# A change to a kernel

A Trainium2 kernel in raw Bass. Each change is traced through the code before it is run; then its result is given, and at the end why.

## The inputs

From the reference program:

~~~python
D_MODEL = 1024
BATCH = 1
SEQ = 512
DEPTH = 1
HEAD_DIM = 64
N_SB_HEADS = 8
N_FOX_HEADS = 8
SB_WIDTH = N_SB_HEADS * HEAD_DIM
FOX_WIDTH = N_FOX_HEADS * HEAD_DIM
MIX_WIDTH = SB_WIDTH + FOX_WIDTH
IN_WIDTH = 3 * SB_WIDTH + 3 * FOX_WIDTH + N_FOX_HEADS
D_FF = 2816
BLOCK_Q = 128
N_MOD = 9
EPS = 1e-6
CHUNK = 64
N_META = 16
Q_BLOCK = 128
GLA_HEADS = 4
GLA_DK = 64
GLA_DV = 128
GLA_GATE_RANK = 16
GLA_TAU = 16.0
GLA_QK = GLA_HEADS * GLA_DK
GLA_VW = GLA_HEADS * GLA_DV
MLA_HEADS = 4
MLA_Q_RANK = 256
MLA_KV_RANK = 128
MLA_NOPE = 128
MLA_ROPE = 64
MLA_V = 128
MLA_OUT = MLA_HEADS * MLA_V
ROPE_BASE = 10000.0
D_MIX = GLA_VW + MLA_OUT
IN_WIDTHS = (GLA_QK, GLA_QK, GLA_VW, GLA_VW, GLA_GATE_RANK, MLA_Q_RANK, MLA_KV_RANK, MLA_ROPE)
D_IN = sum(IN_WIDTHS)
N_GROUPS = 8
EXPERTS_PER_GROUP = 8
N_EXPERTS = N_GROUPS * EXPERTS_PER_GROUP
TOP_K = 2
D_EXPERT = 512
MOE_BLOCK = 128
_drawn_inputs = setup_inputs
def setup_inputs(seed=0):
    out = dict(first_inputs(seed))
    for name, value in second_inputs(seed + 1).items():
        if name != "x":
            out[name + "_2"] = value
    return out
def setup_inputs(seed=0):
    import zlib
    import numpy as np
    out = dict(_drawn_inputs(seed))
    spreads = {}
    factors = {'g_ffn1': 4.005,
     'g_mix': 2.908,
     'g_q': 6.484,
     'g_k': 7.056,
     'g_ffn2': 4.01,
     'mix_norm_2': 3.181,
     'gla_b_a_2': 2.67,
     'gla_out_norm_2': 4.666,
     'mla_q_norm_2': 8.0,
     'mla_kv_norm_2': 8.0,
     'ffn_norm_2': 2.772,
     'router_group_b_2': 6.252,
     'router_expert_b_2': 21.369,
     'final_norm_2': 7.98}
    for name, (base, spread) in spreads.items():
        noise = np.random.default_rng([zlib.crc32(name.encode()), seed]).standard_normal(out[name].shape)
        drawn = base * np.exp(spread * noise) if base else spread * noise
        out[name] = jnp.asarray(drawn.astype(out[name].dtype))
    for name, factor in factors.items():
        out[name] = (out[name] * factor).astype(out[name].dtype)
    return out
~~~

## The kernel

This version passes the check below. Parts that the changes do not touch are left out, as marked.

~~~python
from contextlib import ExitStack
import numpy as np
import concourse.bass as bass
from concourse import mybir
ALU = mybir.AluOpType
ACT = mybir.ActivationFunctionType
F32 = mybir.dt.float32
I32 = mybir.dt.int32
U32 = mybir.dt.uint32
AX_X = mybir.AxisListType.X
P = 128
D = 1024
KC = D // P
SEQ = 512
META = 16
TOK = SEQ + META
FF = 2816
FC = FF // P
EPS = 1e-6
HD = 64
N_SLOT = 6
SLOT = 4096
TILE_AT = [0, 128, 384, 768]
TRI = 1280
OFF_DIAG = [(i, k) for i in range(4) for k in range(i)]
BLOCK_AT = {(i, i): i for i in range(4)}
BLOCK_AT.update({ik: 4 + n for n, ik in enumerate(OFF_DIAG)})
COLS = {}
def _cols():
    at = 0
    for name, n in (("c", 8), ("b_mod", 72), ("g_ffn1", 8), ("g_mix", 8), ("g_ffn2", 8), ("mix_norm_2", 8),
                    ("gla_out_norm_2", 4), ("mla_q_norm_2", 2), ("mla_kv_norm_2", 1), ("gla_b_a_2", 2),
                    ("g_q", 4), ("g_k", 4)):
        COLS[name] = (at, n)
        at += n
    return at
N_COLS = _cols()
LAST_LEFT = 10
GH = 4
CHUNK = 64
N_CHUNK = SEQ // CHUNK
ROPE = 64
NOPE = 128
MLA_SCALE = (NOPE + ROPE) ** -0.5
D_IN2 = 2000
NG, NE = 8, 64
DE = 512
CAP = 64
N_ASG = 2 * SEQ
MAX_BLOCKS = NE + (N_ASG - NE) // CAP
MAX_PAIRS = (MAX_BLOCKS + 1) // 2
TAB = 2 * MAX_PAIRS + 4
FAR = 8192.0
NT = SEQ // P
CONST = {}
def constant_tables():
    p = np.arange(P)[:, None]
    j = np.arange(P)[None, :]
    parts = [("ident", (p == j) * 1.0),
             ("ones", np.ones((P, P))),
             ("head_ones", (p // HD == j // HD) * 1.0),
             ("after", (p > j) * -1e30 * 0 + (j > p) * -1e30),
             ("strict_t", (p < j) * 1.0)]
# ... lines 64 to 71 left out
    parts.append(("chunk_causal", ((p <= j) & (p // CHUNK == j // CHUNK)) * 1.0))
    freq = (np.float32(10000.0) ** (-np.arange(0, ROPE, 2, dtype=np.float32) / np.float32(ROPE))).astype(np.float32)
    angle = (np.arange(TOK, dtype=np.float32)[:, None] * freq[None, :]).astype(np.float32).T
    rows = np.zeros((P, TOK), np.float32)
    rows[0:ROPE] = np.concatenate([np.cos(angle), np.cos(angle)], axis=0)
    parts.append(("rope_cos", rows))
    rows = np.zeros((P, TOK), np.float32)
    rows[0:ROPE] = np.concatenate([-np.sin(angle), np.sin(angle)], axis=0)
    parts.append(("rope_sin", rows))
    parts.append(("iota8", np.broadcast_to(np.arange(8.0), (P, 8))))
    parts.append(("block_first", np.broadcast_to(np.arange(0.0, CAP * (TAB + 1), CAP), (P, TAB + 1))))
    parts.append(("block_no", p * 1.0))
    parts.append(("iota_cap", np.broadcast_to(np.arange(float(CAP)), (P, CAP))))
    asg = 2 * (np.arange(NT)[None, :, None] * P + np.arange(P)[:, None, None]) + np.arange(2)[None, None, :] + 1
    parts.append(("asg1", asg.reshape(P, 2 * NT) * 1.0))
    parts.append(("tok1", ((asg - 1) // 2 + 1).reshape(P, 2 * NT) * 1.0))
    at = 0
    for name, t in parts:
        CONST[name] = (at, t.shape[1])
        at += t.shape[1]
    return np.ascontiguousarray(np.concatenate([t for _, t in parts], axis=1).astype(np.float32))
CONST_ARRAY = constant_tables()
class Uses:
    def __init__(self):
        self.filled = [0] * N_SLOT
        self.freed = [1] * N_SLOT
    def take(self, s, dmas, times=1):
        before = (self.filled[s], self.freed[s])
        self.filled[s] += 16 * dmas * times
        self.freed[s] += times
        return before
def build(nc, a, out):
    ctx = ExitStack()
    with ctx:
        def sb(name, shape, dt=F32):
            return ctx.enter_context(nc.sbuf_tensor(name, shape, dt))
        def sem(name):
            return ctx.enter_context(nc.semaphore(name))
        ring = [sb(f"slot{s}", [P, SLOT]) for s in range(N_SLOT)]
# ... lines 111 to 121 left out
        ps = ctx.enter_context(nc.psum_tensor("ps", [P, 8, 512], F32))
        def const(name):
            at, n = CONST[name]
            return cst[:, at:at + n]
        def col(name, j=None):
            at, n = COLS[name]
            return cols[:, at:at + n] if j is None else cols[:, at + j:at + j + 1]
        ident, ones = const("ident"), const("ones")
# ... lines 130 to 132 left out
        gate = [small[:, 40 + 8 * r:48 + 8 * r] for r in range(3)]
        eps_col = sb("eps_col", [P, 1])
        def part(at, n):
            return big[:, at:at + n]
# ... lines 137 to 141 left out
        PT = part(1536 + 2 * TRI, TRI).rearrange("p (b q) -> p b q", q=P)
        oT = part(5376, 4096).rearrange("p (c t) -> p c t", c=8)
        FL = big[:, 9472:9984]
        FR = big[:, 9984:10496]
# ... lines 146 to 154 left out
        filled = [sem(f"filled{s}") for s in range(N_SLOT)]
        freed = [sem(f"freed{s}") for s in range(N_SLOT)]
        s_phase = [sem(f"phase_done{n}") for n in range(LAST_LEFT + 2)]
        s_vec = sem("vector_step")
# ... lines 159 to 231 left out
        PB = [tmp[:, j, :] for j in range(2)]
# ... lines 233 to 260 left out
        u_dram = nc.dram_tensor("normed_tokens", (SEQ, D), F32, kind="Internal").ap()
        y_dram = nc.dram_tensor("expert_rows", (N_ASG, D), F32, kind="Internal").ap()
# ... lines 263 to 266 left out
        def scratch(*shape):
            n = 1
            for m in shape:
                n *= m
            ap = rb[:, at[0]:at[0] + n]
            at[0] += n
            if len(shape) == 1:
                return ap
            names = "abcd"[:len(shape)]
            return ap.rearrange("p (" + " ".join(names) + ") -> p " + " ".join(names),
                                **{c: m for c, m in zip(names[1:], shape[1:])})
# ... lines 278 to 284 left out
        slot = scratch(NT, NE)
        cnt, nblk, blk_end = (scratch(NE) for _ in range(3))
        pos = scratch(NT, 2)
        t2 = scratch(2 * NT)
        expert_col = scratch(1)
# ... lines 290 to 337 left out
        s_lg = sem("logits_done")
# ... lines 339 to 343 left out
        s_be = sem("block_expert_ready")
# ... lines 345 to 351 left out
        s_mg = sem("expert_gate_done")
        s_mu = sem("expert_up_done")
        s_my = sem("expert_down_done")
# ... lines 355 to 369 left out
        def w2(n):
            return ring[2 + n][:, 0:KC * ITEMS2[n][1]].rearrange("p (k n) -> p k n", k=KC)
        UNITS = [(0, 0, P, False, gq[:, 0]), (0, P, P, False, gq[:, 1]), (0, 2 * P, P, True, gk[:, 0]), (0, 3 * P, P, True, gk[:, 1]),
# ... lines 373 to 377 left out
        GATE_PAIRS = {11: 0, 13: 2}
        TILE0 = [0] + [META + P * t for t in range(NT)]
        TILEN = [META] + [P] * NT
        def halves(ap):
            return ap.rearrange("p (b n) -> p b n", b=2)
        def unit_psum(n):
            b = 2 * (n % 4)
            _, _, m, wide, _ = UNITS[n]
            return ps[0:m, b:b + 2, 0:TOK // 2] if wide else ps[0:m, b, :]
        def unit_dst(n):
            return halves(UNITS[n][4]) if UNITS[n][3] else UNITS[n][4]
        spare = sb("spare", [1, 4])
        def mla_z(un):
            t = un % NT
            at = 1024 * (un % 2) + 512
            return flat[:, at - META:at + P * (t + 1)]
        PH = {}
        def phase_end(eng, n):
            eng.drain().then_inc(s_phase[min(n, LAST_LEFT + 1)], 1)
            eng.wait_ge(s_phase[min(n, LAST_LEFT + 1)], 4 * max(1, n - LAST_LEFT))
        def phase_left(eng, n):
            eng.drain().then_inc(s_phase[n], 1)
        HALVES = {0: [(META, SEQ)], 1: [(META, SEQ)], 2: [(META, SEQ)], 3: [(0, TOK // 2), (TOK // 2, TOK // 2)]}
        w_mod = a["w_mod"][0].rearrange("(k p) n -> p k n", p=P)
# ... lines 402 to 404 left out
        DOWN_ITEMS = [(f0, min(8, FC - f0)) for f0 in range(0, FC, 8)]
        N_GU = FC // 2
        def gu_view(s):
            return ring[s][:, :].rearrange("p (g k n) -> p g k n", g=2, k=KC)
        def down_slot(ps_, n):
            return 3 + n
        MOD_FIRST = 4
        MOD_LAST = (0, 1, 2)
# ... lines 413 to 418 left out
        def _(sp):
            u = Uses()
            sp.dma_start(cst[:, :], a["const"]).then_inc(s_in, 16)
            sp.dma_start(cols[:, :], a["cols"]).then_inc(s_in, 16)
            sp.dma_start(bf[:, :], a["b_f"].rearrange("a h -> h a")).then_inc(s_in, 16)
# ... lines 424 to 427 left out
            def refill(s, k):
                if isinstance(k, int) and k == 0:
                    return
                sp.wait_ge(freed[s], k)
            def mod_item(s, k, item):
                sp.wait_ge(freed[s], k)
                sp.dma_start(ring[s][:, :].rearrange("p (k n) -> p k n", k=KC),
                             w_mod[:, :, bass.ds(item * 512, 512)]).then_inc(filled[s], 16)
            for s in range(MOD_FIRST):
                mod_item(s, u.take(s, 1)[1], s)
            def ffn(r):
# ... lines 439 to 441 left out
                def gate_up(s, k, item):
                    sp.wait_ge(freed[s], k)
                    for g, w in enumerate((wg, wu)):
                        sp.dma_start(gu_view(s)[:, g], w[:, :, bass.ds(item * 256, 256)]).then_inc(filled[s], 16)
                base = [u.take(s, 2, N_GU // 2)[1] for s in range(2)]
                base2 = u.take(2, 1, N_GU)[1] if r == 0 else 0
# ... lines 448 to 455 left out
                for half in range(2):
                    for n, (f0, nf) in enumerate(DOWN_ITEMS):
                        s = down_slot(half, n)
                        sp.wait_ge(freed[s], u.take(s, 1)[1])
                        sp.dma_start(ring[s][:, 0:nf * 512].rearrange("p (f n) -> p f n", f=nf),
                                     wd[:, f0:f0 + nf, half * 512:half * 512 + 512]).then_inc(filled[s], 16)
# ... lines 462 to 464 left out
            def pairs(s, at):
                k = u.take(s, 3, 4)[1]
                view = ring[s][:, 0:KC * 384].rearrange("p (k w n) -> p k w n", k=KC, w=3)
                with sp.Fori(0, 4) as i:
                    sp.wait_ge(freed[s], i + k)
                    for w in range(3):
                        sp.dma_start(view[:, :, w], w_in[:, :, bass.ds(at + w * 512 + i * P, P)]).then_inc(filled[s], 16)
            ffn(0)
            pairs(2, 0)
            pairs(3, 1536)
            for n, s in enumerate((4, 5)):
                sp.wait_ge(freed[s], u.take(s, 1)[1])
                sp.dma_start(ring[s][:, :].rearrange("p (f n) -> p f n", f=4), w_o[:, 4 * n:4 * n + 4, :])\
                    .then_inc(filled[s], 16)
            ffn(1)
            for n, (c0, w) in enumerate(ITEMS2):
                sp.wait_ge(freed[2 + n], u.take(2 + n, 1)[1])
                sp.dma_start(w2(n), w_in2[:, :, c0:c0 + w]).then_inc(filled[2 + n], 16)
            sp.wait_ge(freed[2], u.take(2, 3)[1])
            sp.dma_start(w_a2, a["gla_w_a2_2"][0]).then_inc(filled[2], 16)
            sp.dma_start(w_qb, a["mla_w_qb_2"][0].rearrange("(k p) n -> p k n", p=P)).then_inc(filled[2], 16)
            sp.dma_start(w_kvb, a["mla_w_kvb_2"][0]).then_inc(filled[2], 16)
            for n, s in enumerate((4, 5)):
                sp.wait_ge(freed[s], u.take(s, 1)[1])
                sp.dma_start(ring[s][:, :].rearrange("p (f n) -> p f n", f=4), w_out2[:, 4 * n:4 * n + 4, :])\
                    .then_inc(filled[s], 16)
            sp.wait_ge(freed[3], u.take(3, 3)[1])
            sp.dma_start(wr[:, :, 0:NG], a["router_group_w_2"][0].rearrange("(k p) n -> p k n", p=P)).then_inc(filled[3], 16)
            sp.dma_start(wr[:, :, NG:], a["router_expert_w_2"][0].rearrange("(k p) n -> p k n", p=P)).then_inc(filled[3], 16)
            sp.dma_start(bias_row, a["router_bias"].to_broadcast([P, NG + NE])).then_inc(filled[3], 16)
            sp.wait_ge(s_mo, GH * NT)
            sp.dma_start(gain_row, a["ffn_norm_2"].to_broadcast([P, D])).then_inc(s_row, 16)
            for t in range(NT):
                sp.wait_ge(s_un, t + 1)
                sp.dma_start(u_dram[t * P:(t + 1) * P, :], u2[:, t, :]).then_inc(s_ud, 16)
            sp.wait_ge(s_ud, 16 * NT)
            k01 = [u.take(s, 0)[1] for s in (0, 1)]
            first = [u.take(s, 1)[1] for s in range(N_SLOT)]
            for s in range(N_SLOT):
                sp.wait_ge(freed[s], first[s])
            sp.wait_ge(s_bet, 2)
            n_pairs = sp.value_load(pairs_ix[0:1, 0:1], min_val=2, max_val=MAX_PAIRS)
            experts = [[a[f"expert_w_{n}_2"][0].rearrange("e (p k) n -> e p (k n)", p=P) for n in ("gate", "up")],
                       a["expert_w_down_2"][0].rearrange("e (f p) n -> e p f n", p=P)]
            with sp.Fori(0, n_pairs) as i:
                for j in range(2):
                    e = sp.value_load(expert_ix[0:1, bass.ds(i * 2 + j, 1)], min_val=0, max_val=NE - 1)
                    for n, done in enumerate((s_mg, s_mu)):
                        sp.wait_ge(done, i * 2 + (j + 1))
                        sp.dma_start(ring[3 * j + n][:, :], experts[0][n][bass.ds(e, 1)].rearrange("e p n -> (e p) n"))\
                            .then_inc(filled[3 * j + n], 16)
                    sp.wait_ge(s_my, i * 2 + (j + 1))
                    sp.dma_start(ring[3 * j + 2][:, :].rearrange("p (f n) -> p f n", f=4),
                                 experts[1][bass.ds(e, 1)].rearrange("e p f n -> (e p) f n")).then_inc(filled[3 * j + 2], 16)
            sp.wait_ge(s_phase[LAST_LEFT + 1], 4 * (21 - LAST_LEFT))
            rows = y_dram.rearrange("(t p k) d -> t p k d", p=P, k=2)
            for t in range(NT):
                sp.dma_start(y2[t], rows[t]).then_inc(s_y2[t], 16)
                if t == 0:
                    sp.dma_start(gain_row, a["final_norm_2"].to_broadcast([P, D])).then_inc(s_row, 16)
            for t in range(NT):
                sp.wait_ge(s_fin, t + 1)
                sp.dma_start(out[0, t * P:(t + 1) * P, :], h2[:, t, :]).then_inc(s_out, 16)
            sp.wait_ge(s_out, 16 * NT)
        @block.tensor
        def _(pe):
            u = Uses()
            mm = nc.tensor.matmul
            for s in range(4):
                pe.drain().then_inc(freed[s], 1)
            pe.wait_ge(s_in, 64)
            pe.wait_ge(s_x, 32)
# ... lines 537 to 546 left out
            for s in (4, 5):
                pe.drain().then_inc(freed[s], 1)
            phase_end(pe, 1)
            def norm_sum(r, n):
                pe.wait_ge(s_sq, KC * r + n + 1)
                for b, (t0, w) in enumerate(HALVES[r]):
                    last = mm(ps[:, b, 0:w], ones, tmp[:, n % 2, t0:t0 + w], start=(n == 0), stop=(n == KC - 1))
                last.then_inc(s_ss, 1)
            pe.wait_ge(s_cact, 1)
            for s in range(MOD_FIRST):
                pe.wait_ge(filled[s], u.take(s, 1)[0] + 16)
                w = ring[s][:, :].rearrange("p (k n) -> p k n", k=KC)
                for k in range(KC):
                    last = mm(ps[0:1, 1 + s, :], c_act[:, k:k + 1], w[:, k, :], start=(k == 0), stop=(k == KC - 1))
                last.then_inc(freed[s], 1)
                for n in range(3 * s, min(3 * s + 3, KC)):
                    norm_sum(0, n)
            pe.drain().then_inc(s_mod, 1)
            pe.wait_ge(s_mrow, 1)
            for m in range(4 * MOD_FIRST):
                last = nc.tensor.transpose(ps[:, 6, m:m + 1], mod_row[:, m * P:(m + 1) * P], ident[0:1, 0:1])
            last.then_inc(s_mod, 1)
            pe.drain().then_inc(s_msum, 1)
            def mod_sum(src, at):
                for j in range(4):
                    last = mm(ps[:, 4, bass.ds(at + j, 1)], src[:, j * P:(j + 1) * P], ones[:, 0:1], start=True, stop=True)
                last.then_inc(s_msum, 1)
            def norm(r):
                for n in range(KC):
                    norm_sum(r, n)
            def ffn(r):
                def gate_up(s, have, n0):
                    pe.wait_ge(filled[s], have)
                    w = gu_view(s)
                    for j in range(2):
# ... lines 582 to 589 left out
                        last.then_inc(s_gu, 1)
                    pe.drain().then_inc(freed[s], 1)
                base = [u.take(s, 2, N_GU // 2)[0] for s in range(2)]
                if r == 0:
# ... lines 594 to 606 left out
                for half in range(2):
                    bank = 4 if half == 0 else 0
                    for n, (f0, nf) in enumerate(DOWN_ITEMS):
                        s = down_slot(half, n)
                        pe.wait_ge(filled[s], u.take(s, 1)[0] + 16)
                        w = ring[s][:, 0:nf * 512].rearrange("p (f n) -> p f n", f=nf)
                        for f in range(nf):
                            for d in range(4):
                                last = mm(ps[:, bank + d, :], w[:, f, d * P:(d + 1) * P], aT[:, f0 + f, :],
                                          start=(f0 + f == 0), stop=(f0 + f == FC - 1))
                        pe.drain().then_inc(freed[s], 1)
                    pe.drain().then_inc(s_dn, 1)
                    if r == 0 and half == 0:
                        for s in MOD_LAST:
# ... lines 621 to 626 left out
            def qk_projection(s, have, i, fox, heads):
# ... lines 628 to 635 left out
                if fox:
                    pe.wait_ge(s_qc, i + 5)
                    pe.wait_ge(s_qsq, 2 * i + 1)
                    mm(ps[:, 7, :], const("head_ones"), buf1[:, 0:512], start=True, stop=True).then_inc(s_qss, 1)
            def pair(s, have, i, fox, after):
                w = ring[s][:, 0:KC * 384].rearrange("p (k w n) -> p k w n", k=KC, w=3)
# ... lines 642 to 731 left out
            for n, (it, c0, m, wide, _) in enumerate(UNITS):
                if it != item:
                    if item >= 0:
                        pe.drain().then_inc(freed[2 + item], 1)
                    item = it
                    pe.wait_ge(filled[2 + it], u.take(2 + it, 1)[0] + 16)
                if n >= 4:
                    pe.wait_ge(s_p2c[n % 2], (n - 4) // 2 + 1)
# ... lines 740 to 752 left out
                last.then_inc(s_p2, 1)
            pe.drain().then_inc(freed[5], 1)
            phase_end(pe, 11)
            pe.wait_ge(filled[2], u.take(2, 3)[0] + 48)
            for p in range(2):
                for g in range(2):
# ... lines 759 to 783 left out
            def gla_scores(h):
                p, lo = h // 2, h % 2 * HD
                for b in range(NT):
                    last = mm(ps[:, 0, b * P:(b + 1) * P], km[lo:lo + HD, p, META + b * P:META + (b + 1) * P],
                              gq[lo:lo + HD, p, b * P:(b + 1) * P], start=True, stop=True)
                last.then_inc(s_at2, 1)
            gla_scores(0)
            for h in range(GH):
# ... lines 792 to 805 left out
                pe.wait_ge(s_gsq, h + 1)
                mm(ps[:, 2, :], ones, osq, start=True, stop=True).then_inc(s_gss, 1)
            phase_end(pe, 13)
            NU = 0
# ... lines 810 to 831 left out
            def scores(un):
                h, t = un // NT, un % NT
                b = 2 * (un % 2)
                q0 = t * P
                for first, (lhs, rhs) in enumerate(((qn[:, h, q0:q0 + P], kn[:, h, :]), (qr[:, h, q0:q0 + P], kr[0:ROPE, :]))):
                    mm(ps[:, b, 512 - META:512], lhs, rhs[:, 0:META], start=(first == 0), stop=(first == 1))
                    last = mm(ps[:, b + 1, 0:P * (t + 1)], lhs, rhs[:, META:META + P * (t + 1)], start=(first == 0), stop=(first == 1))
                last.then_inc(s_mz, 1)
# ... lines 840 to 850 left out
                    pe.wait_ge(s_me, un + 1)
                    scores(un + 2)
                pe.wait_ge(s_mtc, 5 + un + 1)
                if un >= 2:
                    pe.wait_ge(s_mo, un - 1)
                dst = ps[:, 6 + un % 2, 0:P]
                mm(dst, mv[0:META, 0, h * P:(h + 1) * P], mPT[0:META, 0, :], start=True, stop=False)
                for b in range(t + 1):
                    last = mm(dst, mv[:, 1 + b, h * P:(h + 1) * P], mPT[:, 1 + b, :], start=False, stop=(b == t))
                last.then_inc(s_mpv, 1)
            phase_end(pe, 15)
            u.take(0, 0), u.take(1, 0)
            pe.drain().then_inc(freed[2], 1)
            for n, s in enumerate((4, 5)):
                pe.wait_ge(filled[s], u.take(s, 1)[0] + 16)
            wo = [ring[s][:, :].rearrange("p (f n) -> p f n", f=4) for s in (4, 5)]
            for t in range(NT):
                b = 4 * (t % 2)
                if t >= 2:
                    pe.wait_ge(s_h2, t - 1)
                for k in range(KC):
                    last = nc.tensor.transpose(ps[:, b + k // 4, (k % 4) * P:(k % 4 + 1) * P],
                                               xT[:, k, META + t * P:META + (t + 1) * P], ident)
                last.then_inc(s_xr, 1)
                for g in range(2):
# ... lines 876 to 879 left out
            for s in (4, 5):
                pe.drain().then_inc(freed[s], 1)
            phase_end(pe, 16)
            for k in range(KC):
                if k == 0:
                    pe.wait_ge(s_un, NT)
                for t in range(NT):
                    last = nc.tensor.transpose(ps[:, k, t * P:(t + 1) * P], u2[:, t, k * P:(k + 1) * P], ident)
                last.then_inc(s_ut, 1)
            pe.wait_ge(s_utc, KC)
            pe.wait_ge(filled[3], u.take(3, 3)[0] + 48)
            for t in range(NT):
                for k in range(KC):
                    last = mm(ps[:, 0, t * 72:(t + 1) * 72], uT[:, k, t * P:(t + 1) * P], wr[:, k, :],
                              start=(k == 0), stop=(k == KC - 1))
            last.then_inc(s_lg, 1)
            for s in (0, 1, 3):
                pe.drain().then_inc(freed[s], 1)
            pe.wait_ge(s_M, 1)
            for t in [NT] + list(range(NT)):
                for q in range(min(t + 1, NT)):
                    last = mm(ps[:, 1 if t < NT else 5, t % NT * NE:(t % NT + 1) * NE], const("strict_t") if q == t else ones,
                              Mh[:, q, :], start=(q == 0), stop=(q == min(t, NT - 1)))
                if t in (NT, NT - 1):
                    last.then_inc(s_rk, 1)
            pe.wait_ge(s_be, 1)
            nc.tensor.transpose(ps[0:1, 4, 0:P], expert_col, ident).then_inc(s_tb, 1)
            pe.drain().then_inc(s_mg, 1)
            pe.drain().then_inc(s_mu, 1)
            pe.drain().then_inc(s_my, 1)
            pe.wait_ge(s_pos, 1)
            for w in range(2):
# ... lines 912 to 918 left out
            def turn_rows(j):
                for k in range(KC):
                    last = nc.tensor.transpose(ps[:, 4 + j, k * CAP:(k + 1) * CAP],
                                               xs[j].rearrange("p (m k) -> p k m", k=KC)[:, k, :], ident[0:CAP, 0:CAP])
                last.then_inc(s_xt, 1)
            def gate_up(j, n, i16, rows, hidden=None):
                pe.wait_ge(s_xtc, n)
                for g in range(2):
                    pe.wait_ge(filled[3 * j + g], i16 + (first[3 * j + g] + 16))
                w = [ring[3 * j + g][:, :].rearrange("p (k n) -> p k n", k=KC) for g in range(2)]
                for k in range(KC):
# ... lines 930 to 934 left out
                    for g in range(2):
                        last = mm(ps[g * CAP:(g + 1) * CAP, j, :], xsT[j][:, k, :], w[g][:, k, :], start=(k == 0), stop=(k == KC - 1))
                        if k == KC - 1:
                            last.then_inc((s_mg, s_mu)[g], 1)
            def turn_hidden(j, n):
                if n is not None:
                    pe.wait_ge(s_ha, n)
                for c in range(4):
                    last = nc.tensor.transpose(ps[:, 6 + j, c * CAP:(c + 1) * CAP], hrow[j][:, c * P:(c + 1) * P],
                                               ident[0:CAP, 0:CAP])
                last.then_inc(s_ta, 1)
            def down(j, n, i16):
                pe.wait_ge(filled[3 * j + 2], i16 + (first[3 * j + 2] + 16))
                pe.wait_ge(s_hd, n)
                w = ring[3 * j + 2][:, :].rearrange("p (f n) -> p f n", f=4)
                for c in range(4):
                    for g in range(2):
                        last = mm(ps[g * CAP:(g + 1) * CAP, 2 + j, :], hid[j][:, c, :], w[:, c, g * 512:(g + 1) * 512],
                                  start=(c == 0), stop=(c == 3))
                last.then_inc(s_my, 1)
            pe.wait_ge(s_gat[0], 16)
            pe.drain().then_inc(s_mg, 1)
            pe.drain().then_inc(s_mu, 1)
            pe.drain().then_inc(s_my, 1)
            turn_rows(0)
            gate_up(0, 1, 0, 16)
# ... lines 961 to 989 left out
            def norm_std(r):
                t0, t1 = HALVES[r][0][0], TOK
                for k in range(KC):
                    if r == 2:
                        act.wait_ge(s_xu, k + 1)
                    if k >= 2:
                        act.wait_ge(s_ss, KC * r + k - 1)
                    av(tmp[:, k % 2, t0:t1], xT[:, k, t0:t1], ACT.Square).then_inc(s_sq, 1)
                act.wait_ge(s_ss, KC * (r + 1))
                for b, (h0, w) in enumerate(HALVES[r]):
                    last = av(rstd[:, h0:h0 + w], ps[:, b, 0:w], ACT.Sqrt, scale=1.0 / D, bias=eps_col[:, 0:1])
                last.then_inc(s_std, 1)
            def norm_scaled(r):
                t0, t1 = HALVES[r][0][0], TOK
                if r == 0:
                    act.wait_ge(s_scale, 1)
                for k in range(KC):
                    act.wait_ge(s_nx, KC * r + k + 1)
                    if r < 3:
                        av(hT[:, k, t0:t1], hT[:, k, t0:t1], ACT.Identity, scale=scale[r][:, k:k + 1],
                           bias=modT[:, 24 * r + k:24 * r + k + 1]).then_inc(s_hn, 1)
                    else:
                        av(hT[:, k, t0:t1], hT[:, k, t0:t1], ACT.Copy, scale=col("mix_norm_2", k)).then_inc(s_hn, 1)
            def ffn(r):
                def chunk(j, n):
                    act.wait_ge(s_gu, n + 1)
                    act.wait_ge(s_hid, n + 2 * r + 1)
                    av(eb[:, j, :], ps[:, 2 * j, :], ACT.Exp, scale=-1.0).then_inc(s_ge, 1)
                with act.Fori(0, FC // 2) as i:
                    for j in range(2):
                        chunk(j, FC * r + i * 2 + j)
            def norm(r):
                norm_std(r)
                norm_scaled(r)
# ... lines 1024 to 1039 left out
            def pair_in(i, fox):
                pr = i + (4 if fox else 0)
                act.wait_ge(s_qkv, pr * 3 + 1)
                av(qT, ps[:, 7, :], ACT.Copy, scale=1.0 if fox else HD ** -0.5).then_inc(s_qc, 1)
                if fox:
                    av(buf1[:, 0:512], ps[:, 7, :], ACT.Square).then_inc(s_qsq, 1)
                    act.wait_ge(s_kvc, pr * 2 + 1)
                    av(buf1[:, 512:1024], kT, ACT.Square).then_inc(s_qsq, 1)
                    qk_deviation(i, 0)
            def qk_deviation(i, m):
                act.wait_ge(s_qss, 2 * i + m + 1)
                av(buf1[:, m * 512:(m + 1) * 512], ps[:, 7, :], ACT.Sqrt, scale=1.0 / HD, bias=eps_col[:, 0:1])\
                    .then_inc(s_qstd, 1)
# ... lines 1053 to 1117 left out
            def link(ins):
                ins.then_inc(s_act, 1)
                steps[0] += 1
                act.wait_ge(s_act, steps[0])
# ... lines 1122 to 1150 left out
            def mla_exp(un):
                n = META + P * (un % NT + 1)
                act.wait_ge(s_mb, 12 + un + 1)
                av(PB[un % 2][:, 0:n], mla_z(un), ACT.Exp, bias=glst[:, 20 + un % 2:21 + un % 2],
                   accum_out=glst[:, 22 + un % 2:23 + un % 2]).then_inc(s_me, 1)
# ... lines 1156 to 1179 left out
            def rows_in(j, n):
                act.wait_ge(s_xt, n)
                av(xsT[j].rearrange("p k s -> p (k s)"), ps[:, 4 + j, :], ACT.Copy).then_inc(s_xtc, 1)
            def gate_exp(j, n):
                act.wait_ge(s_mg, n + 2)
                av(sg[j], ps[0:CAP, j, :], ACT.Exp, scale=-1.0).then_inc(s_eg, 1)
            def rows_out(j, n):
                act.wait_ge(s_my, n + 2)
                act.wait_ge(s_ysf, n)
                for g in range(2):
                    last = av(ys[j][:, g * 512:(g + 1) * 512], ps[g * CAP:(g + 1) * CAP, 2 + j, :], ACT.Copy)
                last.then_inc(s_yc, 1)
# ... lines 1192 to 1215 left out
        def _(dve):
# ... lines 1217 to 1220 left out
            def link(ins):
                ins.then_inc(vec_sem[0], 1)
                steps[0] += 1
                dve.wait_ge(vec_sem[0], steps[0])
            def row_norm(t):
                link(v.tensor_tensor_reduce(out=sq_row, in0=h2[:, t, :], in1=h2[:, t, :], scale=1.0, scalar=0.0, op0=ALU.mult,
                                            op1=ALU.add, accum_out=glst[:, 28:29]))
                v.tensor_scalar(glst[:, 29:30], glst[:, 28:29], 1.0 / D, EPS, ALU.mult, ALU.add).then_inc(s_rn, 1)
                rn[0] += 1
                dve.wait_ge(s_rnq, rn[0])
                link(v.reciprocal(glst[:, 30:31], glst[:, 31:32]))
# ... lines 1232 to 1242 left out
            def norm_scale(r):
                v.scalar_tensor_tensor(out=scale[r], in0=modT[:, 24 * r + 8:24 * r + 16], scalar=1.0,
                                       in1=col(("g_ffn1", "g_mix", "g_ffn2")[r]), op0=ALU.add, op1=ALU.mult).then_inc(s_scale, 1)
            def out_gate(r):
                v.tensor_scalar(gate[r], modT[:, 24 * r + 16:24 * r + 24], 1.0, 1.0 if r == 1 else 0.5, ALU.add, ALU.mult)
            def mod_item(s, have, dst):
                dve.wait_ge(filled[s], have)
                w = ring[s][:, :].rearrange("p (k n) -> p k n", k=KC)
                v.tensor_scalar(dst, w[:, 0, :], c_act[:, 0:1], None, ALU.mult).then_inc(s_mstep, 1)
                for k in range(1, KC):
                    yield k
                    last = v.scalar_tensor_tensor(out=dst, in0=w[:, k, :], scalar=c_act[:, k:k + 1], in1=dst,
                                                  op0=ALU.mult, op1=ALU.add)
                    last.then_inc(s_mstep if k < KC - 1 else s_macc, 1)
            v.tensor_scalar(gqs[:, :], col("g_q"), HD ** -0.5, None, ALU.mult)
            def norm(r):
                t0, t1 = HALVES[r][0][0], TOK
                if r in (0, 2):
                    v.tensor_copy(fox_s[:, 12:13], eps_col[:, 0:1]).then_inc(s_hid, 1)
                    v.tensor_copy(fox_s[:, 13:14], eps_col[:, 0:1]).then_inc(s_hid, 1)
                dve.wait_ge(s_std, r + 1)
                link(v.reciprocal(rstd[:, t0:t1], rstd[:, t0:t1]))
                for k in range(KC):
                    v.tensor_tensor(hT[:, k, t0:t1], xT[:, k, t0:t1], rstd[:, t0:t1], ALU.mult).then_inc(s_nx, 1)
# ... lines 1267 to 1335 left out
            def forget_rows(h, lo):
                v.tensor_scalar(FL[lo:lo + 8, :], Fc, ident[0:8, bass.ds(h, 1)], -1.0, ALU.mult, ALU.mult)
                v.tensor_scalar(FR[lo + 32:lo + 40, :], Fc, ident[0:8, bass.ds(h, 1)], None, ALU.mult).then_inc(s_fm, 1)
            def keys_in(pr):
                dve.wait_ge(s_qkv, pr * 3 + 2)
                v.tensor_copy(kT, ps[:, 6, :]).then_inc(s_kvc, 1)
            def values_in(pr):
                dve.wait_ge(s_qkv, pr * 3 + 3)
                v.tensor_copy(vt.rearrange("p t n -> p (t n)"), ps[:, 7, :]).then_inc(s_kvc, 1)
            def qk_rstd(i, m):
                b = buf1[:, m * 512:(m + 1) * 512]
                dve.wait_ge(s_qstd, 2 * i + m + 1)
                v.reciprocal(b, b).then_inc(s_qr, 1)
            def qk_norm(i, m):
                dst, g = ((qT, gqs[:, :]), (kT, col("g_k")))[m]
                dve.wait_ge(s_qr, 2 * i + m + 1)
                v.scalar_tensor_tensor(out=dst, in0=dst, scalar=g[:, bass.ds(i, 1)],
                                       in1=buf1[:, m * 512:(m + 1) * 512], op0=ALU.mult, op1=ALU.mult).then_inc(s_qn, 1)
# ... lines 1354 to 1500 left out
            def gla_mask(h):
                dve.wait_ge(s_at2, h + 1)
                v.tensor_tensor(attS, ps[:, 0, :].rearrange("p (b c) -> p b c", b=4),
                                const("chunk_causal").unsqueeze(1).to_broadcast([P, 4, P]), ALU.mult).then_inc(s_atm, 1)
            gla_mask(0)
            for h in range(GH):
# ... lines 1507 to 1514 left out
            NU = 0
            for h in range(GH):
                for kind in range(3):
# ... lines 1518 to 1521 left out
                    elif kind == 1:
# ... lines 1523 to 1527 left out
                        link(v.tensor_tensor(swap[0:ROPE, 0:SEQ], swap[0:ROPE, 0:SEQ], sin, ALU.mult))
                        v.tensor_tensor(qr[:, h, :], qr[:, h, :], swap[0:ROPE, 0:SEQ], ALU.add).then_inc(s_mb, 1)
                        dve.wait_ge(s_mb, NU + 1)
                    else:
# ... lines 1532 to 1534 left out
            def mla_max(un):
                t = un % NT
                dve.wait_ge(s_mz, NU + un + 1)
                z = ps[0:CHUNK, 2 * (un % 2) + 1, P * t + CHUNK:P * (t + 1)]
                link(v.tensor_scalar(z, z, -1e30, None, ALU.add))
                v.tensor_reduce(glst[:, 20 + un % 2:21 + un % 2], mla_z(un), AX_X, ALU.max, negate=True).then_inc(s_mb, 1)
            def mla_probs(un):
                dve.wait_ge(s_me, un + 1)
                link(v.reciprocal(glst[:, 24 + un % 2:25 + un % 2], glst[:, 22 + un % 2:23 + un % 2]))
                n = META + P * (un % NT + 1)
                v.tensor_scalar(PB[un % 2][:, 0:n], PB[un % 2][:, 0:n], glst[:, 24 + un % 2:25 + un % 2], None, ALU.mult).then_inc(s_mp, 1)
# ... lines 1546 to 1579 left out
            def wide(ap):
                return ap.unsqueeze(2).to_broadcast([P, NT, 8])
            def best(src, top, hot):
                link(v.tensor_reduce(top, src, AX_X, ALU.max))
                link(v.tensor_tensor(t8, src, wide(top), ALU.is_equal))
                link(v.tensor_scalar(t8, t8, -16.0, 16.0, ALU.mult, ALU.add))
                link(v.tensor_tensor(t8, t8, iota8, ALU.add))
                link(v.tensor_reduce(t1, t8, AX_X, ALU.min))
                link(v.tensor_tensor(hot, iota8, wide(t1), ALU.is_equal))
# ... lines 1589 to 1595 left out
            best(el, top2, hot2)
            v.tensor_tensor(rx[:, NT * NG:NT * NG + NT], top2, top1, ALU.subtract).then_inc(s_rx, 1)
            for k, hot in enumerate((hot1, hot2)):
                link(v.tensor_tensor(Mk[k].rearrange("p t (g e) -> p t g e", g=NG), ghot.unsqueeze(3).to_broadcast([P, NT, NG, 8]),
                                     hot.unsqueeze(2).to_broadcast([P, NT, NG, 8]), ALU.mult))
            v.tensor_tensor(Mh, Mk[0], Mk[1], ALU.add).then_inc(s_M, 1)
            dve.wait_ge(s_rx, 2)
            link(v.tensor_reduce(gsum, rx[:, 0:NT * NG].rearrange("p (t n) -> p t n", t=NT), AX_X, ALU.add))
            e2 = rx[:, NT * NG:NT * NG + NT]
            link(v.scalar_tensor_tensor(out=gsum, in0=e2, scalar=1.0, in1=gsum, op0=ALU.add, op1=ALU.mult))
            link(v.reciprocal(gates[:, :, 0], gsum))
            v.tensor_tensor(gates[:, :, 1], gates[:, :, 0], e2, ALU.mult)
            v.memset(xs[0], 0.0)
            v.memset(xs[1], 0.0)
            dve.wait_ge(s_rk, 1)
            link(v.tensor_copy(cnt, ps[:, 5, 0:NE]))
            link(v.tensor_scalar(nblk, cnt, 0.0, None, ALU.is_gt))
            for m in range(1, SEQ // CAP):
                link(v.scalar_tensor_tensor(out=nblk, in0=cnt, scalar=float(CAP * m), in1=nblk, op0=ALU.is_gt, op1=ALU.add))
            link(v.tensor_tensor_scan(blk_end, ones[:, 0:NE], nblk, 0.0, ALU.mult, ALU.add))
            link(v.tensor_scalar(cnt, blk_end, const("block_no"), None, ALU.is_le))
            link(v.tensor_reduce(expert_col, cnt, AX_X, ALU.add))
            v.tensor_scalar(expert_col, expert_col, float(NE - 1), None, ALU.min).then_inc(s_be, 1)
            link(v.tensor_scalar(ge[0:1, 0, 0:TAB // 2], const("block_first")[0:1, 0:TAB // 2], 2.0 / CAP, 1.0, ALU.mult, ALU.add))
            link(v.tensor_scalar(ge[0:1, 0, 0:TAB // 2], ge[0:1, 0, 0:TAB // 2], blk_end[0:1, NE - 1:NE], None, ALU.is_le))
            link(v.tensor_reduce(t2[0:1, 0:1], ge[0:1, 0, 0:TAB // 2], AX_X, ALU.add))
            v.tensor_copy(pairs_ix[0:1, 0:1], t2[0:1, 0:1])
            v.tensor_scalar(pairs_ix[0:1, 1:2], t2[0:1, 0:1], -1.0, None, ALU.add).then_inc(s_bet, 1)
            dve.wait_ge(s_tb, 1)
            v.tensor_copy(expert_ix[:, :], ps[0:1, 4, 0:P]).then_inc(s_bet, 1)
            link(v.tensor_tensor(nblk, blk_end, nblk, ALU.subtract))
            dve.wait_ge(s_rk, 2)
            link(v.scalar_tensor_tensor(out=slot, in0=nblk.unsqueeze(1).to_broadcast([P, NT, NE]), scalar=float(CAP),
                                        in1=ps[:, 1, 0:NT * NE].rearrange("p (t e) -> p t e", t=NT), op0=ALU.mult, op1=ALU.add))
            for k in range(2):
                link(v.tensor_tensor(Mk[k], Mk[k], slot, ALU.mult))
                link(v.tensor_reduce(pos[:, :, k], Mk[k], AX_X, ALU.add))
            pos8 = pos.rearrange("p t k -> p (t k)")
            link(v.tensor_tensor(ge, pos8.unsqueeze(2).to_broadcast([P, 2 * NT, TAB + 1]),
                                 const("block_first").unsqueeze(1).to_broadcast([P, 2 * NT, TAB + 1]), ALU.is_ge))
            v.tensor_tensor(block_hot, ge[:, :, 0:TAB], ge[:, :, 1:TAB + 1], ALU.subtract)
            link(v.tensor_reduce(t2, ge, AX_X, ALU.add))
            link(v.tensor_scalar(t2, t2, -1.0, -float(CAP), ALU.add, ALU.mult))
            link(v.tensor_tensor(t2, pos8, t2, ALU.add))
            link(v.tensor_tensor(slot_hot[0], t2.unsqueeze(2).to_broadcast([P, 2 * NT, CAP]),
                                 const("iota_cap").unsqueeze(1).to_broadcast([P, 2 * NT, CAP]), ALU.is_equal))
# ... lines 1642 to 1653 left out
            at = steps[0]
            def hidden(j, n, done):
                dve.wait_ge(s_eg, n)
                v.tensor_scalar(sg[j], sg[j], 1.0, None, ALU.add).then_inc(s_vec, 1)
                dve.wait_ge(s_vec, done + 1)
                v.reciprocal(sg[j], sg[j]).then_inc(s_vec, 1)
                dve.wait_ge(s_vec, done + 2)
                v.tensor_tensor(sg[j], ps[0:CAP, j, :], sg[j], ALU.mult).then_inc(s_vec, 1)
                dve.wait_ge(s_vec, done + 3)
                dve.wait_ge(s_mu, n + 2)
                v.tensor_tensor(hrow[j], ps[CAP:2 * CAP, j, :], sg[j], ALU.mult).then_inc(s_ha, 1)
            def hidden_in(j, n):
                dve.wait_ge(s_ta, n)
                v.tensor_copy(hid[j].rearrange("p c s -> p (c s)"), ps[:, 6 + j, 0:4 * CAP]).then_inc(s_hd, 1)
# ... lines 1668 to 1682 left out
            def final_row(t):
                dve.wait_ge(s_fst, t + 1)
                link(v.reciprocal(glst[:, 40 + t:41 + t], glst[:, 36 + t:37 + t]))
                if t == 0:
                    dve.wait_ge(s_row, 32)
                v.scalar_tensor_tensor(out=h2[:, t, :], in0=h2[:, t, :], scalar=glst[:, 40 + t:41 + t], in1=gain_row,
                                       op0=ALU.mult, op1=ALU.mult).then_inc(s_fin, 1)
# ... lines 1690 to 1700 left out
        def _(pool):
# ... lines 1702 to 1704 left out
            def settle(cell=0):
                return pool.tensor_tensor(spare[:, cell:cell + 1], spare[:, 2:3], spare[:, 2:3], ALU.add)
            def gather(j, b, copies):
                pool.tensor_copy(tcol[j][:, :], tok_ix[:, bass.ds(b, 1)]).then_inc(s_pix, 1)
                pool.wait_ge(s_pix, copies)
                settle()
                pool.indirect_dma_start(xs[j], None, u_dram, bass.IndirectOffsetOnAxis(tcol[j][:, :], 0),
                                        bounds_check=SEQ - 1, oob_is_err=False).then_inc(s_gat[j], 16)
            pool.memset(spare[:, :], 0.0).then_inc(s_pix, 1)
            pool.wait_ge(s_pix, 1)
# ... lines 1715 to 1717 left out
            def scatter(j, b, copies, n, earlier):
                if earlier is not None:
                    pool.wait_ge(s_scat[j], earlier)
                    settle(1).then_inc(s_ysf, 1)
                pool.tensor_copy(acol[j][:, :], asg_ix[:, bass.ds(b, 1)]).then_inc(s_pix, 1)
                pool.wait_ge(s_pix, copies)
                pool.wait_ge(s_yc, n)
                settle()
                pool.indirect_dma_start(y_dram, bass.IndirectOffsetOnAxis(acol[j][:, :], 0), ys[j], None,
                                        bounds_check=N_ASG - 1, oob_is_err=False).then_inc(s_scat[j], 16)
# ... lines 1728 to 1748 left out
_INS = ["x", "w_mod", "w1_gate", "w1_up", "w1_down", "w_in", "b_f", "w_o", "w2_gate", "w2_up", "w2_down", "meta_tokens_2",
        "w_in_2", "gla_w_a2_2", "mla_w_qb_2", "mla_w_kvb_2", "w_out_2", "ffn_norm_2", "router_group_w_2", "router_expert_w_2",
        "expert_w_gate_2", "expert_w_up_2", "expert_w_down_2"]
def kernel(**inputs):
# ... lines 1753 to 1761 left out
    args = {name: nc.dram_tensor(f"in_{name}", x.shape, mybir.dt.from_np(x.dtype), kind="ExternalInput").ap()
            for name, x in arrays.items()}
    out = nc.dram_tensor("out_0", (1, SEQ, D), F32, kind="ExternalOutput").ap()
# ... lines 1765 to 1768 left out
~~~

## The check

Each version is built for the chip and then run in the instruction-level simulator with its race detector on. The run must end, and the outputs must be finite and agree with the reference within bounds. A version can fail by a data race, a semaphore race, a deadlock, NaN or inf, wrong values, a read of memory that it has not written, or a refusal by the build. The simulator fills memory that was never written with NaN and refuses most reads of bytes that still belong to an earlier tile.

## Change 1, to the kernel above

~~~diff
--- before.py
+++ after.py
@@ -81,6 +81,7 @@
     parts.append(("iota8", np.broadcast_to(np.arange(8.0), (P, 8))))
     parts.append(("block_first", np.broadcast_to(np.arange(0.0, CAP * (TAB + 1), CAP), (P, TAB + 1))))
     parts.append(("block_no", p * 1.0))
+    parts.append(("block_self", np.where(p < NE, p, 0) * 1.0))
     parts.append(("iota_cap", np.broadcast_to(np.arange(float(CAP)), (P, CAP))))
     asg = 2 * (np.arange(NT)[None, :, None] * P + np.arange(P)[:, None, None]) + np.arange(2)[None, None, :] + 1
     parts.append(("asg1", asg.reshape(P, 2 * NT) * 1.0))
@@ -492,30 +493,37 @@
             sp.dma_start(wr[:, :, 0:NG], a["router_group_w_2"][0].rearrange("(k p) n -> p k n", p=P)).then_inc(filled[3], 16)
             sp.dma_start(wr[:, :, NG:], a["router_expert_w_2"][0].rearrange("(k p) n -> p k n", p=P)).then_inc(filled[3], 16)
             sp.dma_start(bias_row, a["router_bias"].to_broadcast([P, NG + NE])).then_inc(filled[3], 16)
+            experts = [[a[f"expert_w_{n}_2"][0].rearrange("e (p k) n -> e p (k n)", p=P) for n in ("gate", "up")],
+                       a["expert_w_down_2"][0].rearrange("e (f p) n -> e p f n", p=P)]
+            def expert_part(j, n, e):
+                if n < 2:
+                    sp.dma_start(ring[3 * j + n][:, :], experts[0][n][bass.ds(e, 1)].rearrange("e p n -> (e p) n"))\
+                        .then_inc(filled[3 * j + n], 16)
+                else:
+                    sp.dma_start(ring[3 * j + 2][:, :].rearrange("p (f n) -> p f n", f=4),
+                                 experts[1][bass.ds(e, 1)].rearrange("e p f n -> (e p) f n")).then_inc(filled[3 * j + 2], 16)
+            k01 = [u.take(s, 0)[1] for s in (0, 1)]
+            first = [u.take(s, 1)[1] for s in range(N_SLOT)]
             sp.wait_ge(s_mo, GH * NT)
             sp.dma_start(gain_row, a["ffn_norm_2"].to_broadcast([P, D])).then_inc(s_row, 16)
+            for n in range(3):
+                sp.wait_ge(freed[n], first[n])
+                expert_part(0, n, 0)
             for t in range(NT):
                 sp.wait_ge(s_un, t + 1)
                 sp.dma_start(u_dram[t * P:(t + 1) * P, :], u2[:, t, :]).then_inc(s_ud, 16)
+            for n in (1, 2, 0):
+                sp.wait_ge(freed[3 + n], first[3 + n])
+                expert_part(1, n, 1)
             sp.wait_ge(s_ud, 16 * NT)
-            k01 = [u.take(s, 0)[1] for s in (0, 1)]
-            first = [u.take(s, 1)[1] for s in range(N_SLOT)]
-            for s in range(N_SLOT):
-                sp.wait_ge(freed[s], first[s])
             sp.wait_ge(s_bet, 2)
             n_pairs = sp.value_load(pairs_ix[0:1, 0:1], min_val=2, max_val=MAX_PAIRS)
-            experts = [[a[f"expert_w_{n}_2"][0].rearrange("e (p k) n -> e p (k n)", p=P) for n in ("gate", "up")],
-                       a["expert_w_down_2"][0].rearrange("e (f p) n -> e p f n", p=P)]
-            with sp.Fori(0, n_pairs) as i:
+            with sp.Fori(1, n_pairs) as i:
                 for j in range(2):
                     e = sp.value_load(expert_ix[0:1, bass.ds(i * 2 + j, 1)], min_val=0, max_val=NE - 1)
-                    for n, done in enumerate((s_mg, s_mu)):
+                    for n, done in enumerate((s_mg, s_mu, s_my)):
                         sp.wait_ge(done, i * 2 + (j + 1))
-                        sp.dma_start(ring[3 * j + n][:, :], experts[0][n][bass.ds(e, 1)].rearrange("e p n -> (e p) n"))\
-                            .then_inc(filled[3 * j + n], 16)
-                    sp.wait_ge(s_my, i * 2 + (j + 1))
-                    sp.dma_start(ring[3 * j + 2][:, :].rearrange("p (f n) -> p f n", f=4),
-                                 experts[1][bass.ds(e, 1)].rearrange("e p f n -> (e p) f n")).then_inc(filled[3 * j + 2], 16)
+                        expert_part(j, n, e)
             sp.wait_ge(s_phase[LAST_LEFT + 1], 4 * (21 - LAST_LEFT))
             rows = y_dram.rearrange("(t p k) d -> t p k d", p=P, k=2)
             for t in range(NT):
@@ -860,7 +868,8 @@
                 last.then_inc(s_mpv, 1)
             phase_end(pe, 15)
             u.take(0, 0), u.take(1, 0)
-            pe.drain().then_inc(freed[2], 1)
+            for s in range(3):
+                pe.drain().then_inc(freed[s], 1)
             for n, s in enumerate((4, 5)):
                 pe.wait_ge(filled[s], u.take(s, 1)[0] + 16)
             wo = [ring[s][:, :].rearrange("p (f n) -> p f n", f=4) for s in (4, 5)]
@@ -893,8 +902,7 @@
                     last = mm(ps[:, 0, t * 72:(t + 1) * 72], uT[:, k, t * P:(t + 1) * P], wr[:, k, :],
                               start=(k == 0), stop=(k == KC - 1))
             last.then_inc(s_lg, 1)
-            for s in (0, 1, 3):
-                pe.drain().then_inc(freed[s], 1)
+            pe.drain().then_inc(freed[3], 1)
             pe.wait_ge(s_M, 1)
             for t in [NT] + list(range(NT)):
                 for q in range(min(t + 1, NT)):
@@ -1609,13 +1617,13 @@
             v.memset(xs[1], 0.0)
             dve.wait_ge(s_rk, 1)
             link(v.tensor_copy(cnt, ps[:, 5, 0:NE]))
-            link(v.tensor_scalar(nblk, cnt, 0.0, None, ALU.is_gt))
-            for m in range(1, SEQ // CAP):
+            link(v.tensor_scalar(nblk, cnt, float(CAP), None, ALU.is_gt))
+            for m in range(2, SEQ // CAP):
                 link(v.scalar_tensor_tensor(out=nblk, in0=cnt, scalar=float(CAP * m), in1=nblk, op0=ALU.is_gt, op1=ALU.add))
-            link(v.tensor_tensor_scan(blk_end, ones[:, 0:NE], nblk, 0.0, ALU.mult, ALU.add))
+            link(v.tensor_tensor_scan(blk_end, ones[:, 0:NE], nblk, float(NE), ALU.mult, ALU.add))
             link(v.tensor_scalar(cnt, blk_end, const("block_no"), None, ALU.is_le))
             link(v.tensor_reduce(expert_col, cnt, AX_X, ALU.add))
-            v.tensor_scalar(expert_col, expert_col, float(NE - 1), None, ALU.min).then_inc(s_be, 1)
+            v.tensor_scalar(expert_col, expert_col, const("block_self"), float(NE - 1), ALU.add, ALU.min).then_inc(s_be, 1)
             link(v.tensor_scalar(ge[0:1, 0, 0:TAB // 2], const("block_first")[0:1, 0:TAB // 2], 2.0 / CAP, 1.0, ALU.mult, ALU.add))
             link(v.tensor_scalar(ge[0:1, 0, 0:TAB // 2], ge[0:1, 0, 0:TAB // 2], blk_end[0:1, NE - 1:NE], None, ALU.is_le))
             link(v.tensor_reduce(t2[0:1, 0:1], ge[0:1, 0, 0:TAB // 2], AX_X, ALU.add))
@@ -1623,10 +1631,16 @@
             v.tensor_scalar(pairs_ix[0:1, 1:2], t2[0:1, 0:1], -1.0, None, ALU.add).then_inc(s_bet, 1)
             dve.wait_ge(s_tb, 1)
             v.tensor_copy(expert_ix[:, :], ps[0:1, 4, 0:P]).then_inc(s_bet, 1)
+            first_slot = const("block_first")[:, 0:NE]
             link(v.tensor_tensor(nblk, blk_end, nblk, ALU.subtract))
+            link(v.tensor_scalar(nblk, nblk, -1.0, float(CAP), ALU.add, ALU.mult))
+            link(v.tensor_tensor(nblk, nblk, first_slot, ALU.subtract))
             dve.wait_ge(s_rk, 2)
-            link(v.scalar_tensor_tensor(out=slot, in0=nblk.unsqueeze(1).to_broadcast([P, NT, NE]), scalar=float(CAP),
-                                        in1=ps[:, 1, 0:NT * NE].rearrange("p (t e) -> p t e", t=NT), op0=ALU.mult, op1=ALU.add))
+            rank = ps[:, 1, 0:NT * NE].rearrange("p (t e) -> p t e", t=NT)
+            link(v.scalar_tensor_tensor(out=slot, in0=rank, scalar=float(CAP), in1=nblk.unsqueeze(1).to_broadcast([P, NT, NE]),
+                                        op0=ALU.is_ge, op1=ALU.mult))
+            link(v.tensor_tensor(slot, rank, slot, ALU.add))
+            link(v.tensor_tensor(slot, slot, first_slot.unsqueeze(1).to_broadcast([P, NT, NE]), ALU.add))
             for k in range(2):
                 link(v.tensor_tensor(Mk[k], Mk[k], slot, ALU.mult))
                 link(v.tensor_reduce(pos[:, :, k], Mk[k], AX_X, ALU.add))
~~~

### Trace

1. Hunks in order.
 - `constant_tables` gains `block_self`, a [128,1] column.
 - SP: `expert_part` is factored out and `k01` and `first` move up. Pair 0 is loaded statically (expert 0 into slots 0, 1, 2; expert 1 into slots 4, 5, 3), and the loop starts at 1.
 - PE: `freed[0]` and `freed[1]` are raised after phase 15 instead of after the logits; `freed[3]` stays after the logits.
 - DVE: `nblk` counts only overflow blocks, the scan starts at 64, `expert_col` adds `block_self`, and `slot` is rebuilt from `rank` (PSUM bank 1), `nblk` and `first_slot`.

2. Constant. `np.where(p < NE, p, 0) * 1.0` has shape [128,1], so `CONST["block_self"]` is one column. Tables are addressed by name, and later columns shift by one. `const("block_self")` is a [P,1] fp32 scalar operand, which the Trainium skill allows on the Vector engine, with the second scalar an immediate. SBUF growth is 4 bytes per partition.

3. Block counts. `cnt` comes from bank 5 and holds all-ones column sums, equal on every partition. `nblk` starts as cnt > 64, then adds m = 2..7, i.e. thresholds 128..448. For cnt = 0 or 64 it gives 0; for 65 it gives 1; for 512 it gives 7. That is ceil(cnt/64) - 1 for nonempty experts. The scan with initial 64 gives `blk_end` = 64 + inclusive overflow. Each overflow is at most (cnt-1)/64, so the total overflow is at most 15, and 79 blocks equals `MAX_BLOCKS`. Pairs are at most 40, against `max_val=MAX_PAIRS` = 40.

4. Block to expert. On partition 5, every `blk_end` is at least 64, so the is_le sum is 0 and `block_self` gives 5. Partition 63 gives 63. On partition 64 `block_self` is 0 and the sum counts experts with `blk_end <= 64`, which is the index of the first expert with overflow. Past the last block the sum is 64 and the min makes it 63. Static experts 0 and 1 therefore match blocks 0 and 1.

5. Pair count. The tested values are 2k+1 for k = 0..41. With 64 blocks, 32 are at most 64; with 79 blocks, 40 are. So `n_pairs` is 32 to 40 and `Fori(1, n_pairs)` is never empty.

6. Slots. `nblk` becomes exclusive start minus 1, times 64, minus 64e. For e = 3 with exclusive start 64: 63*64 - 192 = 3840. Rank 10 gives 0 + 10 + 192 = 202, block 3 row 10. Rank 64 gives 3840 + 64 + 192 = 4096, block 64 row 0. Rank 127 lands at 4159, block 64 row 63. All integers are exact in fp32. `first_slot` reads columns 0..63 of the 85-column `block_first`. Each new instruction has at most one PSUM input, and dependent ones carry `link`.

7. Could bank 1 be overwritten during the second read of `rank`? The next printed PE write there is `gate_up` for j = 1. `pe.wait_ge(s_pos, 1)` and the gather waits stand before it, and the gathered indices derive from `pos`, hence from `slot`. The added read comes before `pos`.

8. Semaphores of the expert loop. Two drains put `s_mg`, `s_mu` and `s_my` at 2 before block 0. Trip i = 1, j = 0 waits for 3, which block 0's own matmuls raise; j = 1 waits for 4, block 1. A middle trip i = 16, j = 0 waits for 33, met by block 30, the slot's previous user. The last trip of 40, i = 39, j = 1, waits for 80, met by block 77. The removed trip-0 waits were for 1 and 2, which only the drains met. `filled[3*j+n]` still rises by 16 per pair, so `gate_up(0, 1, 0, 16)` sees `first + 16` from the static load.

9. Counts of `freed`. `first` is taken after every earlier take on SP, including `u.take(3, 3)`, and after the zero-DMA takes of slots 0 and 1. PE still raises each of 0, 1, 2, 3 once, so the targets are unchanged. `filled[3]` gets its new increment only after `freed[3]`, which follows PE's wait for 48.

10. Deadlock? SP now blocks on `freed[0..2]` after `gain_row` is issued. These follow `phase_end(pe, 15)` and need nothing later from SP. `freed[4]` and `freed[5]` follow PE's matmuls of phase 16, before `phase_end(pe, 16)`; `freed[3]` follows logits, which need `s_un`, `s_utc` and the earlier `filled[3]`. The u_dram stores are already issued by then, and the gathers come after `s_ud`. No cycle appears.

11. Are slots 0, 1 and 2 still holding live data when the load starts in phase 16? Earlier, SP stored `u2`, waited for `s_ud` and `s_bet`, and only then wrote the ring. Now slots 0 to 2 are overwritten while `h2` and `u2` are being made. In the printed lines, slot 2 holds `w_a2`, `w_qb` and `w_kvb`, whose PE use lies before phase 15, and `phase_end` joins four engines. Slots 0 and 1 have a zero-DMA use, meaning workspace. Where `u2`, `uT` and `sq_row` lie is left out. No printed line puts them in the ring.

12. Is slot 3 idle at its release? `wr` was loaded after waiting `freed[3]`, and PE's logits are its only printed reader. `pe.drain()` covers that reader; the Trainium skill says drain waits for the engine to go fully idle. But `bias_row` was loaded beside it on `filled[3]`, and its reader is left out; a bias add after `s_lg` would no longer be ordered by `s_bet`. If `bias_row` is a view of slot 3, the expert 1 gate load would race with that read. Its definition is left out, so this remains open.

13. Empty experts. A block may now have no rows. Both `xs` buffers are memset first, and both indirect DMAs use `oob_is_err=False` with a bounds check. Blocks were already partly empty, so a fully empty one uses finite rows and stores nothing, provided the left-out index filling marks empty rows as far for every block.

14. Weighing. The numbering, expert map, pair count, loop waits and semaphore counts all close on printed lines. The riskiest new access is the early load of slot 3 beside `bias_row`, with the loads of slots 0 and 1 next. `pe.drain().then_inc(freed[3], 1)` after the logits closes slot 3 for `wr` only, and the phase 15 barrier closes mixing-phase uses of slots 0 to 2. With no printed overlap, a pass is the likelier forecast, and a data race is the main alternative.

Verdict before the run: it passes the check (chance of passing: 60 in 100).

### Result

The version failed with a data race.

~~~text
RaceCondition: Single-core race (core 0)
READ(slot3) without proper synchronization with prior op WRITE(slot3) that updates filled3 to 352, but this READ only waited on filled3 >= 336. The prior op is SDMA packets on HWDGE queue of SP (qSPDynamicHW) engines 0,1,2,3,4,5,6,7,8,9,10,11,12,13,14,15 (#128 on engine 0).
Prior Instruction I-277 :  SP DMACopy wait:S[freed3]>=12 out=[dt.float32@slot3_set:[[4096, 128], [1, 4096]]] in=[dt.float32@in_expert_w_gate_2_set+524288:[[4096, 128], [1, 4096]]] queue=qSPDynamicHW mode=Copy oob_is_err=True cce_op=AluOpType.bypass single_packet=False ant_dge_precooked=True  update:S[filled3]+=16
Current Instruction I-4763 : DVE TensorTensor wait:S[logits_done]>=1 out=[dt.float32@hT_set:[[4224, 128], [1, 288]]] in=[dt.float32@ps_set:[[4096, 128], [1, 288]], dt.float32@slot3_set+3200:[[4096, 128], [0, 4], [1, 72]]] op=AluOpType.add  update:S[vector_step]++1
~~~

## Trying a fix

Step 12 left this open. The WRITE waiting for `freed3` >= 12 is expert 1's gate load, raising `filled3` to 352; the DVE add after `logits_done` reads `bias_row` at slot3+3200, covered only to 336. Slot 3's release must also follow that add; PE's `s_M` wait supplies this.

~~~diff
--- before.py
+++ after.py
@@ -903,6 +903,6 @@
                               start=(k == 0), stop=(k == KC - 1))
             last.then_inc(s_lg, 1)
+            pe.wait_ge(s_M, 1)
             pe.drain().then_inc(freed[3], 1)
-            pe.wait_ge(s_M, 1)
             for t in [NT] + list(range(NT)):
                 for q in range(min(t + 1, NT)):
~~~

The add raises `vector_step`, likely through `link`, so DVE has it finished before raising `s_M`. PE then releases slot 3, and SP's load follows. The number of `freed[3]` increments is unchanged. No cycle appears: the `u_dram` stores are issued before SP's wait, and the printed path to `s_M` needs nothing later from SP. A hidden fault in the left-out index filling for empty blocks remains possible, but a pass is likely. Chance of passing: 86 in 100.

The patched version passed the check.

The run confirms that the moved release removes the reported race and that nothing else fails the check; the patched version was not run on a chip. The patch cures the fault. It gives up part of the early start of expert 1's gate load, which now also waits for the routing up to `Mh`. "must" is too strong: SP could wait on `s_bet` before that one load. That the read range is `bias_row`, and that DVE finishes the add before it raises `s_M`, rest on left-out lines.

## Why change 1 failed

A refill of a slot has to be ordered after every reader of what was loaded into it, and `pe.drain()` vouches for PE alone. Before the change, `sp.wait_ge(s_bet, 2)` stood ahead of every expert load, and DVE raises `s_bet` well after the logits are biased. A chip would be exposed too: per the Trainium skill, engines run independently and synchronise only through semaphores, so expert weights could replace the bias.

The trace in hindsight. Step 12 reached the place, noting that "a bias add after `s_lg` would no longer be ordered by `s_bet`", but left it open because the view's definition is left out; step 14 then forecast a pass from "no printed overlap". Printed lines pointed further. SP loads `wr` and `bias_row` under one `sp.wait_ge(freed[3], u.take(3, 3)[1])` and three increments of `filled[3]`, a strong sign that all three loads are contents of slot 3. A router bias added to the logits has its reader after `s_lg`, and the expert routing is printed on DVE, which a PE drain does not cover.

Step 8 is loose on "the last trip of 40": `Fori(1, n_pairs)` makes at most 39 trips, and i = 39 occurs only when `n_pairs` is 40.

To carry over. When a DMA refill is moved ahead of a later wait, list every engine that still reads or writes the slot's bytes, and check that the refill is ordered after each such access, by the release or by another wait; a drain alone vouches only for its own engine.
